# A change to a kernel

A Trainium2 kernel in raw Bass. Each change is traced through the code before it is run; then its result is given, and at the end why.

## The inputs

From the reference program:

~~~python
D_MODEL = 1024
BATCH = 1
SEQ = 256
DEPTH = 2
MEM_LEN = 256
HEAD_DIM = 64
EPS = 1e-6
A_WIDTH = D_MODEL // 2
A_HEADS = A_WIDTH // HEAD_DIM
MOBA_BLOCK = 256
MOBA_TOPK = 3
MOBA_QCHUNK = 64
B_HEADS = 4
B_VW = D_MODEL // 4
B_DV = B_VW // B_HEADS
B_DK = B_DV // 2
B_KW = B_HEADS * B_DK
GATE_RANK = 16
GATE_TEMP = 16.0
GLA_CHUNK = 64
M_WIDTH = D_MODEL // 4
M_HEADS = 4
M_DH = M_WIDTH // M_HEADS
IN_SPLITS = (A_WIDTH, A_WIDTH, A_WIDTH, A_WIDTH,
             B_KW, B_KW, B_VW, B_VW, GATE_RANK,
             M_WIDTH, M_WIDTH)
IN_PROJ = sum(IN_SPLITS)
CHUNK = 64
N_MIXERS = 2
D_FF = 256 * ((8 * D_MODEL // 3 + 255) // 256)
RMS_EPS = 1e-6
L2_EPS = 1e-6
SC_WIDTH = 3
GDN_HEAD_DIM = 128
GDN_K_HEADS = D_MODEL // 128
GDN_V_HEADS = 2 * GDN_K_HEADS
GDN_KEY_DIM = GDN_K_HEADS * GDN_HEAD_DIM
GDN_VAL_DIM = GDN_V_HEADS * GDN_HEAD_DIM
GDN_CONV_WIDTH = 4
GDN_CONV_DIM = 2 * GDN_KEY_DIM + GDN_VAL_DIM
GDN_IN_DIM = GDN_CONV_DIM + GDN_VAL_DIM + 2 * GDN_V_HEADS
def setup_inputs(seed=0):
    out = dict(first_inputs(seed))
    for name, value in second_inputs(seed + 1).items():
        if name != "x":
            out[name + "_2"] = value
    return out
def setup_inputs(seed=0):
    import zlib
    import numpy as np
    out = dict(_drawn_inputs(seed))
    spreads = {}
    factors = {'g_q_moba': 8.0,
     'g_k_moba': 8.0,
     'b_gate_up': 2.892,
     'g_gla_out': 5.729,
     'g_mem': 8.0,
     'g_q_mem': 8.0,
     'g_k_mem': 8.0,
     'gdn_dt_bias_2': 64.0,
     'gdn_norm_w_2': 35.909,
     'gdn_a_log_2': 8.0}
    for name, (base, spread) in spreads.items():
        noise = np.random.default_rng([zlib.crc32(name.encode()), seed]).standard_normal(out[name].shape)
        drawn = base * np.exp(spread * noise) if base else spread * noise
        out[name] = __import__('jax').numpy.asarray(drawn.astype(out[name].dtype))
    for name, factor in factors.items():
        out[name] = (out[name] * factor).astype(out[name].dtype)
    return out
~~~

## The kernel

This version passes the check below. Parts that the changes do not touch are left out, as marked.

~~~python
import math
import numpy as np
import concourse.bass as bass
from concourse import mybir
from contextlib import ExitStack
F32 = mybir.dt.float32
F32R = mybir.dt.float32r
BF16 = mybir.dt.bfloat16
U8 = mybir.dt.uint8
ACT = mybir.ActivationFunctionType
ALU = mybir.AluOpType
AX = mybir.AxisListType
P = 128
# ... lines 14 to 21 left out
class Chain:
    def __init__(self, eng, sem):
        self.eng, self.sem, self.n = eng, sem, 0
# ... lines 25 to 32 left out
class Signal:
    def __init__(self, sem, base):
        self.sem, self.base = sem, base
    def __call__(self, n):
        return self.sem, self.base + n
class Net:
    def __init__(self, nc, ctx, dram):
# ... lines 40 to 52 left out
        self.x_hi = self.sb("x_hi", [P, KT, T], F32R)
        self.x_lo = self.sb("x_lo", [P, KT, T], F32R)
# ... lines 55 to 70 left out
        self.M = [self.ps(f"M{i}") for i in range(2)]
        self.raw_full = [self.sem(f"raw_full{i}") for i in range(RING)]
        self.w_hi_ready = self.sem("w_hi_ready")
        self.w_lo_ready = self.sem("w_lo_ready")
        self.unit_used = self.sem("unit_used")
        self.act_chain = self.sem("act_chain")
# ... lines 77 to 82 stand in the diff
        self.rows_turned = self.sem("rows_turned")
        self.cols_ready = self.sem("cols_ready")
        self.consts = self.sem("consts")
        self.x_halves = [self.sem(f"x_in{c}") for c in range(2)]
        self.out_done = self.sem("out_done")
# ... lines 88 to 91 left out
    def columns(self, ap, width=P, side=0):
        n, row = ap.shape[0], self.next_row[side]
        for at in range(0, P, width):
            self.row_loads[side == 2].append((self.rows[row:row + n, side, at:at + width], ap))
        self.next_row[side] += n
        assert self.next_row[side] <= P
        return self.cols[:, side, row:row + n]
    def vectors(self, name, l, width=P, side=0):
        if name not in self.booked:
            m = self.dram[name]
            self.booked[name] = self.columns(m.rearrange("l (k p) -> (l k) p", p=width), width, side)
        n = self.booked[name].shape[1] // self.dram[name].shape[0]
        return self.booked[name][:, l * n:(l + 1) * n]
    def sb(self, name, shape, dt=F32):
        t = self.ctx.enter_context(self.nc.sbuf_tensor(self.prefix + name, shape, dt))
        size = {BF16: 2, U8: 1}.get(dt, 4) * math.prod(shape[1:])
        if size % 64:
            self.ctx.enter_context(self.nc.sbuf_tensor(self.prefix + name + "_end", [P, 64 - size % 64], U8))
# ... lines 110 to 112 left out
    def ps(self, name):
        return self.ctx.enter_context(self.nc.psum_tensor(name, [P, 512], F32))
    def shared_sem(self, name, total=0):
        if name not in self.shared:
            self.shared[name] = [self.sem(name), 0]
        sem, base = self.shared[name]
        self.shared[name][1] += total
        return Signal(sem, base)
    def sem(self, name):
        return self.ctx.enter_context(self.nc.semaphore(name))
class Walk:
    def __init__(self, net, eng, chain_sem=None):
        self.net, self.eng, self.u = net, eng, 0
        self.chain = Chain(eng, chain_sem) if chain_sem is not None else None
    def load(self, dst_dims, src):
        u, net = self.u, self.net
# ... lines 129 to 142 left out
    def split_hi(self, half=None, half_done=None):
        net, v, act = self.net, self.u, self.eng
# ... lines 145 to 148 left out
        part = slice(n // 2 if half == 1 else 0, n // 2 if half == 0 else n)
# ... lines 150 to 152 left out
        ins = act.activation(net.w_hi[:, v % RING, part], net.raw[:, v % RING, part], ACT.Copy)
        if half != 0:
            ins.then_inc(net.w_hi_ready, 1)
        elif half_done is not None:
            ins.then_inc(half_done, 1)
    def split_lo(self, half=None, half_ready=None, half_done=None):
        net, v, dve = self.net, self.u, self.eng
# ... lines 160 to 163 left out
        part = slice(n // 2 if half == 1 else 0, n // 2 if half == 0 else n)
        if half_ready is None:
# ... lines 166 to 168 left out
        ins = dve.tensor_tensor(net.w_lo[:, v % RING, part], net.raw[:, v % RING, part],
                                net.w_hi[:, v % RING, part].bitcast(F32), ALU.subtract)
        if half != 0:
            ins.then_inc(net.w_lo_ready, 1)
        elif half_done is not None:
            ins.then_inc(half_done, 1)
    def piece(self, u, x_hi, x_lo, k0, nk, width, pieces, tt, c, ks, out, start, stop):
        net, pe = self.net, self.eng
        n = nk * pieces * width
        assert net.sizes[u] == n, (u, net.sizes[u], n)
        hi = net.w_hi[:, u % RING, 0:n].rearrange("p (k c n) -> p k c n", k=nk, c=pieces)
        lo = net.w_lo[:, u % RING, 0:n].rearrange("p (k c n) -> p k c n", k=nk, c=pieces)
        for k in ks:
            xh = x_hi[:, k0 + k, tt * P:(tt + 1) * P]
            xl = x_lo[:, k0 + k, tt * P:(tt + 1) * P]
# ... lines 184 to 187 left out
    def unit(self, x_hi, x_lo, k0, nk, width, banks, start, stop, pieces=1, quarter=None, ahead=0):
        net, u, pe = self.net, self.u + ahead, self.eng
# ... lines 190 to 193 left out
        for tt in range(TT) if quarter is None else [quarter // 2]:
            for c in range(pieces):
                ks = range(nk) if quarter is None else range(quarter % 2 * nk // 2, (quarter % 2 + 1) * nk // 2)
                mm = self.piece(u, x_hi, x_lo, k0, nk, width, pieces, tt, c, ks, banks[tt][c][:, 0:width],
# ... lines 198 to 202 left out
    def turned_unit(self, x_hi, x_lo, nk, width, bank, quarter):
        net, u, pe = self.net, self.u, self.eng
        n = nk * width
        assert net.sizes[u] == n, (u, net.sizes[u], n)
        hi = net.w_hi[:, u % RING, 0:n].rearrange("p (k n) -> p k n", k=nk)
        lo = net.w_lo[:, u % RING, 0:n].rearrange("p (k n) -> p k n", k=nk)
# ... lines 209 to 211 left out
        for k in range(quarter * nk // 4, (quarter + 1) * nk // 4):
            pe.matmul(out, hi[:, k, :], x_hi[:, k, :], start=k == 0, stop=False)
            pe.matmul(out, lo[:, k, :], x_hi[:, k, :], start=False, stop=False)
            mm = pe.matmul(out, hi[:, k, :], x_lo[:, k, :], start=False, stop=k == nk - 1)
# ... lines 216 to 218 left out
    def first_units(self, pre, banks):
        net, pe = self.net, self.eng
        for tt in range(TT):
            for h in range(2):
                pe.wait_ge(*pre.lo(pre.groups.index((tt, h)) + 1))
                for q in range(2):
# ... lines 225 to 227 left out
                    self.unit(net.x_hi, net.x_lo, 4 * h, 4, 512, banks, h == 0, h == 1, quarter=2 * tt + q,
                              ahead=h if tt == 0 else 0)
    def last_units(self, post, parts):
        net, pe = self.net, self.eng
        u = self.u
        for tt in range(TT):
            for n, (x_hi, x_lo, k0, ready) in enumerate(parts):
                if tt == 0:
                    pe.wait_ge(net.w_lo_ready, u + n + 1)
                    if ready is not None:
                        pe.wait_ge(*ready)
                for c in range(2):
                    mm = self.piece(u + n, x_hi, x_lo, k0, 2, 512, 2, tt, c, range(2), net.A[2 * tt + c][:, :],
                                    False, n == len(parts) - 1)
                    if n == len(parts) - 1 and (tt, c) != (1, 1):
                        mm.then_inc(post.bank_done.sem, 1)
                    if n == len(parts) - 1 and (tt, c) == (1, 0) and post.then is not None:
                        post.then.turn(pe, 0)
                        post.then.turn(pe, 1)
                if tt == 1:
# ... lines 248 to 254 stand in the diff
        if self.joined:
            self.groups = [(0, 0), (0, 1), (1, 0), (1, 1)]
# ... lines 257 to 264 stand in the diff
        self.x_hi = net.x_hi if x_hi is None else x_hi
        self.x_lo = net.x_lo if x_lo is None else x_lo
        self.banks = [net.G[0], net.G[1], net.M[0], net.M[1]]
    def part(self, m, n):
        tt, h = self.groups[n]
        return m[:, 4 * h:4 * h + 4, tt * P:(tt + 1) * P]
    def turn(self, pe, n):
        tt, h = self.groups[n]
        if self.joined:
            pe.wait_ge(*self.x_ready(n + 1))
        elif self.x_step:
            pe.wait_ge(*self.x_ready(self.x_step * (n // 2 + 1)))
        for k in range(4):
            mm = pe.transpose(self.banks[n][:, k * P:(k + 1) * P],
                              self.x[:, tt, (4 * h + k) * P:(4 * h + k + 1) * P], self.net.ident[:, :])
        mm.then_inc(self.turned.sem, 1)
# ... lines 281 to 286 stand in the diff
    def act(self, w):
        for n in range(4):
            self.round(w, n)
    def y(self, n):
        return self.net.tmp[:, n % 2, :].rearrange("p (k t) -> p k t", k=4)
    def gain(self, dve, n):
        tt, h = self.groups[n]
        dve.wait_ge(*self.turned(n + 1))
        if n >= 2:
            dve.wait_ge(*self.lo(n - 1))
        dve.tensor_tensor(self.y(n), self.banks[n][:, :].rearrange("p (k t) -> p k t", k=4),
                          self.g[:, 4 * h:4 * h + 4].unsqueeze(2).to_broadcast([P, 4, P]), ALU.mult)           .then_inc(self.gained.sem, 1)
    def rest(self, dve, n):
        dve.wait_ge(*self.hi(n + 1))
        dve.tensor_tensor(self.part(self.x_lo, n), self.y(n), self.part(self.x_hi, n).bitcast(F32),
                          ALU.subtract).then_inc(self.lo.sem, 1)
    def dve(self, w):
        dve = w.eng
        for n in range(4):
            self.gain(dve, n)
            if n:
                self.rest(dve, n - 1)
        self.rest(dve, 3)
        dve.wait_ge(*self.lo(4))
    def act_r(self, w, r=None):
        act, net = w.eng, self.net
        for tt in range(TT):
# ... lines 314 to 316 left out
        if r is not None:
# ... lines 318 to 321 left out
class Post:
    def __init__(self, net, name, g_row, scale, brow_free):
        self.net, self.g_row, self.scale, self.brow_free = net, g_row, scale, brow_free
        self.then = None
        self.loaded = net.shared_sem("post_brow", 16)
        self.squared = net.shared_sem("post_squared", 4)
        self.half_split = net.shared_sem("post_half_split", 1)
        self.bank_done = net.shared_sem("post_bank", 3)
        self.r_ready = net.shared_sem("post_r", 2)
        self.scaled = net.shared_sem("post_scaled", 4)
        self.x_ready = net.shared_sem("post_x", 4)
    def pool(self, pool):
        if self.brow_free is not None:
# ... lines 335 to 337 left out
        act, net = w.eng, self.net
# ... lines 339 to 344 left out
    def root(self, w, tt):
        act, net = w.eng, self.net
        act.wait_ge(*self.squared(2 * tt + 2))
        ss = net.post_ss[:, tt:tt + 1]
        w.chain(act.activation(ss, net.ss4[:, tt, 1:2], ACT.Copy, scale=1.0 / D, bias=EPS))
        w.chain(act.activation(ss, net.ss4[:, tt, 0:1], ACT.Ln, scale=1.0 / D, bias=ss))
        act.activation(net.post_r[:, tt:tt + 1], ss, ACT.Exp, scale=-0.5).then_inc(self.r_ready.sem, 1)
    def act(self, w):
# ... lines 353 to 359 left out
        if then is not None:
            then.round(w, 0)
        self.squares(w, 1, 0)
        if then is not None:
            then.round(w, 1)
        self.squares(w, 1, 1)
        self.root(w, 1)
        if then is not None:
            then.round(w, 2)
            then.round(w, 3)
    def weigh(self, dve, tt, c):
        net, bank = self.net, self.net.A[2 * tt + c][:, :]
        dve.wait_ge(*self.squared(2 * tt + c + 1))
        dve.scalar_tensor_tensor(out=bank, in0=bank, scalar=self.scale, in1=net.brow[:, c * 512:(c + 1) * 512],
                                 op0=ALU.mult, op1=ALU.mult).then_inc(self.scaled.sem, 1)
    def add(self, dve, tt):
        net = self.net
        dve.wait_ge(*self.r_ready(tt + 1))
        dve.wait_ge(*self.scaled(2 * tt + 2))
        for c in range(2):
            cols = net.x[:, tt, c * 512:(c + 1) * 512]
            dve.scalar_tensor_tensor(out=cols, in0=net.A[2 * tt + c][:, :], scalar=net.post_r[:, tt:tt + 1],
                                     in1=cols, op0=ALU.mult, op1=ALU.add).then_inc(self.x_ready.sem, 1)
    def dve(self, w):
# ... lines 384 to 390 left out
        if then is not None:
            then.gain(dve, 0)
            then.gain(dve, 1)
            then.rest(dve, 0)
            then.rest(dve, 1)
# ... lines 396 to 399 left out
        if then is not None:
            then.gain(dve, 2)
            then.gain(dve, 3)
            then.rest(dve, 2)
            then.rest(dve, 3)
            dve.wait_ge(*then.lo(4))
        dve.wait_ge(*self.x_ready(4))
class Ffn:
    def __init__(self, net, name, w_gu, w_dn, pre_g, post_row, before, brow_free):
        self.net, self.w_gu, self.w_dn = net, w_gu, w_dn
        self.steps = w_dn.shape[0] // 256
        self.pre = Pre(net, name, pre_g, before)
        self.post = Post(net, name, post_row, 0.5, brow_free)
        self.x_ready = self.post.x_ready
        self.clamped = net.shared_sem("ffn_gate", self.steps)
        self.gated = net.shared_sem("ffn_sigmoid", self.steps)
        self.hidden = net.shared_sem("ffn_hidden", self.steps)
        self.h_turned = net.shared_sem("ffn_h_turned", self.steps)
        self.h_hi = net.shared_sem("ffn_h_hi", self.steps)
        self.h_lo = net.shared_sem("ffn_h_lo", self.steps)
        last = self.steps - 1
        order = [("g", 0, 0), ("g", 0, 1), ("g", 1, 0), ("g", 1, 1), ("d", 0)]
        for j in range(2, last):
            order += [("g", j, 0), ("g", j, 1), ("d", j - 1)]
        order[-1:] = [("g", last, 0), ("g", last, 1), ("d", last - 2), ("d", last - 1), ("d", last)]
        self.order, u0 = order, len(net.sizes)
        self.unit_end = {unit: u0 + n + 1 for n, unit in enumerate(order)}
        net.sizes += [4 * 512] * len(order)
        self.post.end = u0 + len(order)
# ... lines 429 to 446 left out
    def banks(self, j):
# ... lines 448 to 453 left out
        net = self.net
# ... lines 455 to 459 left out
        net, pe = self.net, w.eng
        pe.wait_ge(*self.hidden(j + 1))
        bank = self.turn_bank(j)
# ... lines 463 to 468 left out
        net = self.net
        w.eng.wait_ge(*self.h_lo(j + 1))
        w.unit(self.hT_hi, self.hT_lo, 2 * (j % 2), 2, 512, [net.A[0:2], net.A[2:4]], j == 0, False, pieces=2)
    def pe(self, w):
        net, pe = self.net, w.eng
# ... lines 474 to 476 left out
        if self.pre.joined:
            pe.wait_ge(*self.pre.gained(4))
# ... lines 479 to 502 left out
    def hid_hi(self, w, j):
        act = w.eng
        act.wait_ge(*self.h_turned(j + 1))
        at = 2 * (j % 2)
        act.activation(self.hT_hi[:, at:at + 2, :], self.turn_bank(j)[:, :], ACT.Copy).then_inc(self.h_hi.sem, 1)
# ... lines 508 to 526 left out
        net, dve = self.net, w.eng
        dve.wait_ge(net.unit_used, self.unit_end["g", j, 1])
        for tt in range(TT):
# ... lines 530 to 533 left out
        net, dve = self.net, w.eng
        dve.wait_ge(*self.gated(j + 1))
        w.chain(dve.tensor_tensor(self.gs[:, :, :], self.z[:, :, :], self.e[:, :, :], ALU.mult))
        for tt in range(TT):
# ... lines 538 to 541 left out
    def hid_lo(self, w, j):
        dve = w.eng
        dve.wait_ge(*self.h_hi(j + 1))
        at = 2 * (j % 2)
        dve.tensor_tensor(self.hT_lo[:, at:at + 2, :], self.turn_bank(j)[:, :], self.hT_hi[:, at:at + 2, :].bitcast(F32),
                          ALU.subtract).then_inc(self.h_lo.sem, 1)
# ... lines 548 to 657 left out
class Block:
    def __init__(self, net, name, l, dram, gain, before):
        self.net, self.l, self.x_before, self.name = net, l, (before[0] if l else None), name
# ... lines 661 to 664 left out
        self.prev = self.next = None
        self.mem_g = net.vectors("g_mem", l, side=2)
        self.x_g = net.vectors("g_pre", l, side=2)
        self.before = before
# ... lines 669 to 679 left out
        s = lambda n, total: net.shared_sem(f"block_{n}", total)
        self.mem_loaded, self.small_loaded = s("mem_loaded", 16 if l else 0), s("small_loaded", 32)
# ... lines 682 to 709 left out
    def tensors(self, net):
# ... lines 711 to 715 left out
        self.cat = net.sb("cat", [P, TT, D])
# ... lines 717 to 733 left out
        with ExitStack() as alias:
            keep, net.ctx = net.ctx, alias
            self.mem_hi = net.sb("mem_hi", [P, KT, T], F32R)
            self.mem_lo = net.sb("mem_lo", [P, KT, T], F32R)
            net.ctx = keep
        self.QE = net.sb("QE", [P, 8, T])
        self.KE = net.sb("KE", [P, 8, T])
        self.src = {"mk": (self.y["mem"][:, :, 0:256], 4), "qm": (self.y["m"][:, :, 0:256], 4),
                    "qa": (self.y["qa"][:, :, :], 8), "ka": (self.y["ka"][:, :, :], 8),
                    "gla": (self.cat[:, :, 512:768], 4)}
        self.gate_src = {"b": (self.y["gb"][:, :, :], self.gate[:, :, 512:768]),
# ... lines 745 to 751 stand in the diff
    def pair(self, step):
        if step[0] == "levels":
            return [("level", 2 * int(step[1]) + one, step[2]) for one in range(2)]
        if step[0] == "scores":
            return [("score", int(step[1]) + one) for one in range(2)]
# ... lines 757 to 763 left out
    def pool(self, pool):
        net = self.net
        if self.x_before is not None:
            pool.wait_ge(*self.prev.misc_done(len(self.misc)))
            pool.dma_start(self.cat[:, :, :], self.mem_dram).then_inc(self.mem_loaded.sem, 16)
        if self.x_before is not None:
            pool.wait_ge(*self.prev.cat_part(4))
        pool.dma_start(self.w_gate[:, :], self.w_gate_up).then_inc(self.small_loaded.sem, 16)
        pool.dma_start(self.g_gla[:, :], self.g_gla_row.partition_broadcast(P)).then_inc(self.small_loaded.sem, 16)
    def sp(self, w):
        def cols(m, rows, at, width):
            return m[rows[0]:rows[1], at:at + width].rearrange("(k p) n -> p k n", p=P)
        for step in self.steps:
# ... lines 777 to 781 left out
            elif step[1] == "mem":
                if self.prev is None:
                    half = (slice(None), slice(None), slice(h * 512, (h + 1) * 512))
                    w.eng.dma_start(self.cat[half], self.mem_dram[half]).then_inc(w.net.mem_halves[h], 16)
                w.load([4, 512], cols(self.w_mem, (512 * h, 512 * h + 512), 0, 512))
                if h == 1 and self.prev is None:
                    for c in range(2):
                        half = (slice(None), slice(None), slice(c * 512, (c + 1) * 512))
# ... lines 790 to 795 left out
    def pe(self, w):
        net, pe = self.net, w.eng
# ... lines 798 to 805 left out
        def take_g(use):
            n = self.g_no(use)
            if n >= 2:
                before = self.g_uses[n - 2]
                if before[0] == "level":
                    pe.wait_ge(*self.levels_in(self.level_no(before)))
                elif before[1] >= HEADS_A:
                    pe.wait_ge(*self.probs(self.item_no(before[1]) + 1))
                else:
                    pe.wait_ge(*self.maxed(self.item_no(before[1]) + 1))
            return net.G[n % 2]
        for step in self.steps:
            kind = step[0]
            if kind == "mempre" and self.prev is None:
                pe.wait_ge(net.mem_halves[0], 16)
                self.mempre.turn(pe, 0)
                self.mempre.turn(pe, 1)
                pe.wait_ge(net.mem_halves[1], 16)
                self.mempre.turn(pe, 2)
                pe.wait_ge(net.cols_ready, 1)
                self.mempre.turn(pe, 3)
            elif kind == "nextmem" and self.next is not None:
                pe.wait_ge(*self.cat_lo(4))
                pe.wait_ge(*self.probs(len(self.items)))
# ... lines 830 to 836 stand in the diff
                        mm = pe.transpose(net.A[2][:, side * P:(side + 1) * P], net.rows[:, side, :], ident[:, :])
                    mm.then_inc(net.rows_turned, 1)
                self.xpre.pe(pe)
            elif kind == "unit":
                c, h, q = step[1], int(step[2]), int(step[3])
                i = 2 * self.evacs.index(c)
                if h == 0 and q % 2 == 0:
                    if i == 2 and q == 0 and self.prev is None:
# ... lines 845 to 847 left out
                    elif i + q == 0 and self.x_before is not None:
                        pe.wait_ge(*self.x_before(1))
                banks = [[net.A[i % 3]], [net.A[(i + 1) % 3]]]
                if c == "mem":
                    pe.wait_ge(*self.mempre.lo(self.mempre.groups.index((q // 2, h)) + 1))
                    w.unit(self.mem_hi, self.mem_lo, 4 * h, 4, 512, banks, h == 0, h == 1, quarter=q)
                elif c == "rb":
                    if q == 0:
                        pe.wait_ge(*self.xpre.lo(4))
                    w.turned_unit(net.x_hi, net.x_lo, KT, RANK, banks[0][0], q)
                elif c == "gb":
                    w.unit(net.x_hi, net.x_lo, 0, KT, CHUNKS[c][1], banks, True, True, quarter=q)
                else:
                    w.unit(net.x_hi, net.x_lo, 4 * h, 4, 512, banks, h == 0, h == 1, quarter=q)
# ... lines 862 to 887 left out
            elif kind == "levels":
# ... lines 889 to 891 left out
                if part < 2:
                    for n, lev in enumerate((range(0, 4), range(4, 7))[part]):
                        s = LEVELS[lev]
                        for t in range(TT):
                            tok = slice(t * P, (t + 1) * P)
                            for h, bank in heads:
                                rows = slice(DK_B * h, DK_B * (h + 1))
                                right = self.QE[rows, 1 + lev, tok]\
                                    .rearrange("p (b h r) -> p b h r", h=2, r=s)[:, :, 1, :]
                                mm = pe.matmul(bank[:, n * P + t * 64:n * P + (t + 1) * 64],
                                               self.KE[rows, 1 + lev, tok], right,
# ... lines 903 to 905 left out
                    if part == 1:
                        for h, bank in heads:
                            rows = slice(DK_B * h, DK_B * (h + 1))
# ... lines 909 to 911 left out
                else:
                    for t in range(TT):
                        tok = slice(t * P, (t + 1) * P)
                        for h, bank in heads:
                            rows = slice(DK_B * h, DK_B * (h + 1))
                            mm = pe.matmul(bank[:, tok], self.kbT[rows, tok], self.qbT[rows, tok],
# ... lines 918 to 920 left out
            elif kind == "glav":
# ... lines 922 to 924 left out
                cols = slice(256 + HD * h, 256 + HD * (h + 1))
# ... lines 926 to 933 left out
            elif kind == "scores":
# ... lines 935 to 944 left out
                for tt, (at, keys) in enumerate(spans):
                    for n, bank in heads:
                        rows = slice(HD * (n % 2), HD * (n % 2 + 1))
# ... lines 948 to 960 left out
            elif kind == "pv":
# ... lines 962 to 970 left out
                if n < HEADS_A:
                    pe.wait_ge(*self.evacuated(2 * self.evacs.index("va") + 2))
                    v, cols = self.y["va"], slice(HD * n, HD * (n + 1))
                    blocks = [[0], [1, 2]]
                else:
                    v, cols = self.y["mem"], slice(256 + HD * (n - HEADS_A), 256 + HD * (n - HEADS_A + 1))
# ... lines 977 to 983 left out
            elif kind == "cturn":
# ... lines 985 to 987 left out
                for kk in range(2):
                    for tt in range(TT):
                        k = 2 * grp + kk
                        mm = pe.transpose(bank[:, kk * T + tt * P:kk * T + (tt + 1) * P],
                                          self.cat[:, tt, k * P:(k + 1) * P], ident[:, :])
# ... lines 993 to 1004 left out
                       h == 1, h == 0, quarter=q, ahead=int(step in (("out", "0", "0", "0"), ("out", "0", "0", "2"))))
    def level_no(self, use):
        return [u for u in self.g_uses if u[0] == "level"].index(use) + 1
    def act(self, w):
        net, act = self.net, w.eng
# ... lines 1010 to 1021 stand in the diff
            elif kind == "xpre":
                if self.prev is None:
                    act.wait_ge(net.rows_turned, 2)
                    act.activation(net.cols[:, 0:2, :], net.A[2][:, 0:2 * P], ACT.Copy).then_inc(net.cols_ready, 1)
                    act.wait_ge(net.cols_ready, 2)
                self.xpre.act(w)
            elif kind == "rms":
                if step[1] == "mem":
                    self.mempre.act_r(w, self.r_mem)
# ... lines 1031 to 1035 left out
            elif kind == "evac":
# ... lines 1037 to 1041 left out
                if c == "rb":
                    act.activation(self.y_rb[:, :], net.A[i % 3][0:RANK, 0:T], ACT.Copy)\
# ... lines 1044 to 1047 left out
                for tt in range(TT):
                    act.activation(self.y[c][:, tt, :], net.A[(i + tt) % 3][:, 0:width], ACT.Copy,
# ... lines 1050 to 1058 left out
            elif kind in ("turn", "z", "pturn", "cturn"):
# ... lines 1060 to 1064 left out
                if kind == "cturn":
                    g = int(step[1])
                    act.activation(self.catT_hi[g][:, 2 * g:2 * g + 2, :], bank[:, :], ACT.Copy)\
                       .then_inc(self.misc_free.sem, 1)
                    continue
                if kind == "pturn":
                    n = int(step[1])
                    width = (3 if n < HEADS_A else 4) * P
                    ins = act.activation(self.PT[:, self.item_no(n) % 2, 0:width], bank[:, 0:width], ACT.Copy)
                elif kind == "z":
                    ins = act.activation(self.zb[:, :], bank[:, 0:T], ACT.Identity, bias=self.b_gate)
                elif step[1] == "qkb":
                    w.chain.mark(act.activation(self.qbT[:, :], bank[:, 0:T], ACT.Copy, scale=DK_B ** -0.5))
                    ins = act.activation(self.kbT[:, :], bank[:, T:2 * T], ACT.Copy)
                else:
# ... lines 1080 to 1082 left out
                    ins = act.activation(dst[:, first:first + 2, :], bank[:, :], ACT.Copy,
# ... lines 1084 to 1111 left out
            elif kind == "scores":
                for use in self.pair(step):
# ... lines 1114 to 1116 left out
                    for tt in range(TT):
                        if n < HEADS_A:
                            span = slice(0, P) if tt == 0 else slice(P, P + T)
                            src = self.Pb[:, i % 3, span]
                        else:
                            span = slice(tt * T, (tt + 1) * T)
# ... lines 1123 to 1132 left out
                n += 1
                if step[1] == c and (step[2] == "1" or c in ("gb", "rb")):
                    return n
    def dve(self, w):
        net, dve = self.net, w.eng
# ... lines 1138 to 1154 stand in the diff
            elif kind == "xpre":
                if self.prev is None:
                    dve.wait_ge(net.cols_ready, 2)
                self.xpre.dve(w)
            elif kind == "rms" and step[1] == "x":
# ... lines 1160 to 1164 left out
            elif kind == "norm1":
# ... lines 1166 to 1177 left out
                w.chain(dve.tensor_tensor(sq, src, src, ALU.mult))
# ... lines 1179 to 1181 left out
            elif kind == "norm2":
# ... lines 1183 to 1186 left out
                for tt in range(TT):
                    s = src[:, tt, :].rearrange("p (h d) -> p h d", d=HD)
                    r = self.ssh[:, i, tt * heads:(tt + 1) * heads].unsqueeze(2).to_broadcast([P, heads, HD])
                    ins = dve.tensor_tensor(s, s, r, ALU.mult)
# ... lines 1191 to 1193 left out
            elif step == ("turn", "rb"):
# ... lines 1195 to 1197 left out
                dve.tensor_tensor(self.rbT[:, :], self.y_rb[:, :], net.M[m % 2][0:RANK, 0:T], ALU.mult)\
                   .then_inc(self.misc_free.sem, 1)
            elif kind == "decay":
                dve.wait_ge(net.consts, net.masks_at)
                dve.wait_ge(*self.soft(1))
                w.chain(dve.scalar_tensor_tensor(out=self.soft_t[:, :], in0=self.zb[:, :], scalar=0.0,
                                                 in1=self.soft_t[:, :], op0=ALU.min, op1=ALU.subtract))
                w.chain(dve.tensor_tensor_scan(self.decay[:, :], self.ones[:, :], self.soft_t[:, :], 0.0,
                                               ALU.mult, ALU.add))
                for lev, s in enumerate([P] + LEVELS):
                    b = self.decay[:, :].rearrange("p (n s) -> p n s", s=2 * s)
                    mid = b[:, :, s - 1:s].to_broadcast([P, T // (2 * s), 2 * s])
                    ins = dve.tensor_tensor(self.KE[:, lev, :].rearrange("p (n s) -> p n s", s=2 * s),
                                            b, mid, ALU.subtract)
# ... lines 1212 to 1214 left out
            elif kind == "spread":
# ... lines 1216 to 1218 left out
                w.chain(dve.tensor_tensor(self.QE[:, :, :], self.KE[:, :, :],
                                          self.qbT[:, :].unsqueeze(1).to_broadcast(all_levels), ALU.mult))
                dve.tensor_tensor(self.KE[:, :, :], self.KE[:, :, :],
                                  self.kbT[:, :].unsqueeze(1).to_broadcast(all_levels), ALU.mult)\
# ... lines 1223 to 1228 left out
            elif kind == "gate2":
                y, g = self.gate_src[step[1]]
                dve.wait_ge(*self.sigm(self.gates.index(step[1]) + 1))
                w.chain(dve.tensor_tensor(g, g, y, ALU.mult))
# ... lines 1233 to 1256 left out
            elif kind == "gcopy":
                dve.wait_ge(*self.pv_done(1))
                dve.tensor_copy(self.cat[:, :, 512:768], net.A[3][:, :].rearrange("p (t n) -> p t n", t=TT))\
                   .then_inc(self.o_free.sem, 1)
                dve.wait_ge(*self.o_free(1))
            elif kind == "gfin":
                dve.wait_ge(*self.normed(self.norms.index("gla") + 1))
                for tt in range(TT):
                    o = self.cat[:, tt, 512:768].rearrange("p (h d) -> p h d", d=HD)
                    w.chain.mark(dve.tensor_tensor(
                        o, o, self.g_gla[:, :].unsqueeze(1).to_broadcast([P, HEADS_B, HD]), ALU.mult))
                w.chain.sync()
                dve.tensor_tensor(self.cat[:, :, 512:768], self.cat[:, :, 512:768],
                                  self.gate[:, :, 512:768], ALU.mult).then_inc(self.cat_part.sem, 1)
            elif kind == "scores":
                for use in self.pair(step):
# ... lines 1273 to 1277 left out
                    if n < HEADS_A:
                        logits = self.Pb[:, i % 3, 0:P + T]
                        slope = 2.0 ** (-8.0 * (n + 1) / HEADS_A)
                        w.chain(dve.scalar_tensor_tensor(out=logits, in0=net.neg_dist[:, :],
                                                         scalar=slope * HD ** 0.5, in1=bank[:, 0:P + T],
                                                         op0=ALU.mult, op1=ALU.add))
# ... lines 1284 to 1308 left out
            elif kind == "jgate":
# ... lines 1310 to 1313 left out
                dve.tensor_tensor(self.cat[:, :, at:at + 4 * HD], self.cat[:, :, at:at + 4 * HD],
                                  self.gate[:, :, at:at + 4 * HD], ALU.mult).then_inc(self.cat_part.sem, 1)
# ... lines 1316 to 1331 left out
class Conv:
    def __init__(self, net, name, dram, gain, before, brow_free):
        self.net = net
        s = lambda n: net.shared_sem(f"{name}_{n}")
        self.w_in, self.w_out = dram["sc_w_in_2"][0], dram["sc_w_out_2"][0]
        g = dram["norm_g_2"][0]
        self.pre = Pre(net, name, gain(g[2]), before)
        self.post = Post(net, name, g[3], 1.0, brow_free)
        self.x_ready = self.post.x_ready
        taps = dram["sc_conv_w_2"][0]
        self.width = taps.shape[0]
        self.taps = net.columns(taps.rearrange("j (k p) -> (j k) p", p=P))
        self.c_out, self.cv, self.b_out = s("c_out"), s("cv"), s("b_out")
        self.cv_turned, self.b_turned = s("cv_turned"), s("b_turned")
        self.tapped = s("tapped")
        self.y, self.y_hi_ready, self.y_lo_ready = s("y"), s("y_hi"), s("y_lo")
        self.u0 = len(net.sizes)
        net.sizes += [4 * 512] * 16
        self.post.end = self.u0 + 16
        steps = "unit:c:0:0 unit:c:0:1 c:0 unit:v:0:0 unit:v:0:1 cv:0 unit:b:0:0 turncv:0 unit:b:0:1 b:0 " \
                "unit:c:1:0 turnb:0 mul:0 unit:c:1:1 c:1 unit:v:1:0 unit:v:1:1 cv:1 unit:b:1:0 turncv:1 " \
                "unit:b:1:1 b:1 turnb:1 mul:1 out"
        self.steps = [tuple(x.split(":")) for x in steps.split()]
        self.chunks = [("c", 0), ("v", 0), ("b", 0), ("c", 1), ("v", 1), ("b", 1)]
# ... lines 1356 to 1371 left out
    def banks(self, n):
        A = self.net.A
        return (A[0], A[1]) if n % 2 == 0 else (A[2], A[3])
    def pe(self, w):
        net, pe = self.net, w.eng
        if not self.pre.joined:
            self.pre.pe(pe)
        for step in self.steps:
# ... lines 1380 to 1393 left out
            elif kind in ("turncv", "turnb"):
                half = int(step[1])
                src, banks, sem, ready = (self.cvs, net.G, self.cv_turned, self.cv) if kind == "turncv" \
# ... lines 1397 to 1416 left out
    def act(self, w):
        net, act = self.net, w.eng
        if not self.pre.joined:
            self.pre.act(w)
        for step in self.steps:
# ... lines 1422 to 1452 left out
            elif kind == "mul":
                half = int(step[1])
                for pair in range(2):
                    n = 2 * half + pair
                    act.wait_ge(*self.y(n + 1))
                    act.activation(self.y_hi[:, 2 * n:2 * n + 2, :], self.t[:, 2 * pair:2 * pair + 2, :],
                                   ACT.Copy).then_inc(self.y_hi_ready.sem, 1)
# ... lines 1460 to 1463 left out
    def dve(self, w):
        net, dve = self.net, w.eng
        if not self.pre.joined:
            self.pre.dve(w)
        for step in self.steps:
# ... lines 1469 to 1498 left out
            elif kind == "mul":
                half = int(step[1])
                for pair in range(2):
# ... lines 1502 to 1504 left out
                    dve.tensor_tensor(t, t, net.M[pair][:, :], ALU.mult).then_inc(self.y.sem, 1)
# ... lines 1506 to 1638 left out
class Gdn:
    def __init__(self, net, name, dram, gain, before, brow_free):
        self.net, self.name = net, name
        s = lambda n: net.shared_sem(f"{name}_{n}")
# ... lines 1643 to 1713 left out
        self.before = net.sb("gd_before", [P, P])
# ... lines 1715 to 1719 left out
            o_hi, o_lo = (net.sb(f"gd_o_{n}", [P, GV // 2, T], F32R) for n in ("hi", "lo"))
# ... lines 1721 to 1734 left out
        self.S = self.MT
        self.qs = self.Tm
    def pool(self, pool):
        net = self.net
# ... lines 1739 to 1750 left out
        def masked(m, g, lev):
            return pool.tensor_tensor(m, self.MT[g], net.level_f[:, lev, :].unsqueeze(1).to_broadcast([P, 4, P]),
                                      ALU.mult).then_inc(self.c_pool[g % 2].sem, 1)
# ... lines 1754 to 1787 left out
        sem, per = {"pe": (self.c_pe, 12), "act": (self.c_act, 10), "dve": (self.c_dve, 5),
                    "pool": (self.c_pool, 2)}[engine]
# ... lines 1790 to 1846 left out
    def take(self, eng, step):
        b = self.half_of(step)
        before = self.uses[b][:self.uses[b].index(step)]
        if before:
            by = self.released_by(before[-1])
            if by == "ot":
                eng.wait_ge(*self.o_lo_ready(int(before[-1][1]) + 1))
            elif by == "k_min":
                eng.wait_ge(*self.k_min(self.kks.index(before[-1][1:3]) + 1))
            else:
                sem = {"dve": self.bank_dve, "act": self.bank_act}[by][b]
                eng.wait_ge(*sem([self.released_by(x) for x in before].count(by)))
# ... lines 1859 to 1868 left out
        net, pe = self.net, w.eng
# ... lines 1870 to 1992 left out
        net = self.net
# ... lines 1994 to 2082 left out
    def act(self, w):
        net, act = self.net, w.eng
        if not self.pre.joined:
            self.pre.act(w)
        for step in self.steps:
# ... lines 2088 to 2096 left out
            elif kind == "evac":
# ... lines 2098 to 2103 left out
                if c == "ba":
                    act.activation(self.baT, net.A[0][0:32, 0:T], ACT.Copy).then_inc(self.evacuated.sem, 2)
# ... lines 2106 to 2110 left out
            elif kind == "ba":
# ... lines 2112 to 2130 left out
                elif step[1] == "1":
                    bank = self.written(act, step)
                    act.activation(self.G[:, :, :], bank[:, 0:TT * GV].rearrange("p (t h) -> p t h", t=TT),
                                   ACT.Copy).then_inc(self.bank_act[self.half_of(step)].sem, 1)
                    act.wait_ge(*self.bank_act[self.half_of(step)](self.reads(step)))
                    w.chain(act.activation(self.eG[:, :, :], self.G[:, :, :], ACT.Exp))
                    act.activation(self.neG[:, :, :], self.eG[:, :, :], ACT.Copy, scale=-1.0).then_inc(sem.sem, 1)
                elif step[1] == "2":
                    bank = self.written(act, step)
                    act.activation(self.tail[:, :], bank[:, T:T + GV], ACT.Copy).then_inc(self.bank_act[self.half_of(step)].sem, 1)
# ... lines 2141 to 2143 left out
            elif kind == "conv":
# ... lines 2145 to 2147 left out
                if n >= 2:
                    before = self.silus[n - 2]
                    if before[0][0] == "v":
                        act.wait_ge(*self.bank_act[part](self.reads(("vt",) + before)))
                    else:
                        act.wait_ge(*self.l2(self.norms.index(("norm",) + before) + 1))
# ... lines 2154 to 2217 left out
        net, act = self.net, w.eng
# ... lines 2219 to 2271 left out
    def dve(self, w):
        net, dve = self.net, w.eng
        if not self.pre.joined:
            self.pre.dve(w)
        for step in self.steps:
# ... lines 2277 to 2336 left out
            elif kind == "norm":
# ... lines 2338 to 2342 left out
                dve.scalar_tensor_tensor(out=dst, in0=self.t[:, half, :].rearrange("p k t -> p (k t)"),
                                         scalar=P ** -0.5 if c[0] == "q" else 1.0,
                                         in1=self.sg[:, half, :].rearrange("p k t -> p (k t)"),
                                         op0=ALU.mult, op1=ALU.mult).then_inc(self.l2.sem, 1)
# ... lines 2347 to 2430 left out
        net, dve = self.net, w.eng
# ... lines 2432 to 2434 left out
        sem = self.c_dve[i]
# ... lines 2436 to 2479 left out
def program(nc, dram, out, only=None):
    with ExitStack() as ctx:
        net = Net(nc, ctx, dram)
        x_in, out_t = dram["x"][0].rearrange("(t p) d -> p t d", p=P), out[0].rearrange("(t p) d -> p t d", p=P)
        phases, before, brow_free = [], (net.x_in, 1, "columns"), None
        def gain(ap):
            return net.columns(ap.rearrange("(k p) -> k p", p=P))
        plan = only or ["block0", "block1", "ffn00", "conv", "ffn01", "ffn10", "gdn", "ffn11"]
        for what in plan:
# ... lines 2489 to 2513 left out
            before = (ph.x_ready, 1, "columns" if what.startswith("block") else "tokens")
            phases.append(ph)
        net.late_loads = len(net.row_loads[0])
        block = ctx.enter_context(nc.Block())
        @block.sync
        def _(sp):
# ... lines 2520 to 2522 left out
            for n in range(4):
                sp.wait_ge(*before[0](n + 1))
# ... lines 2525 to 2574 left out
        def _(act):
# ... lines 2576 to 2581 left out
            act.activation(net.cols[:, 2, :], net.M[1][:, 0:P], ACT.Copy).then_inc(net.cols_ready, 1)
# ... lines 2583 to 2605 left out
def kernel(**inputs):
# ... lines 2607 to 2610 left out
    for name in INPUTS:
        arrays[f"in_{name}"] = np.ascontiguousarray(inputs[name])
        dram[name] = nc.dram_tensor(f"in_{name}", arrays[f"in_{name}"].shape, F32, kind="ExternalInput").ap()
# ... lines 2614 to 2616 left out
~~~

## The check

Each version is built for the chip and then run in the instruction-level simulator with its race detector on. The run must end, and the outputs must be finite and agree with the reference within bounds. A version can fail by a data race, a semaphore race, a deadlock, NaN or inf, wrong values, a read of memory that it has not written, or a refusal by the build. The simulator fills memory that was never written with NaN and refuses most reads of bytes that still belong to an earlier tile.

## Change 1, to the kernel above

~~~diff
--- before.py
+++ after.py
@@ -77,6 +77,7 @@
         self.dve_chain = self.sem("dve_chain")
         self.params = self.sem("params")
         self.first_params = self.sem("first_params")
+        self.mem_rounded = self.sem("mem_rounded")
         self.first_hi, self.first_lo = self.sem("first_hi"), self.sem("first_lo")
         self.mem_halves = [self.sem(f"mem_in{c}") for c in range(2)]
         self.rows_clear = self.sem("rows_clear")
@@ -248,7 +249,7 @@
                     mm.then_inc(net.unit_used, 1)
         self.u += len(parts)
 class Pre:
-    def __init__(self, net, name, g, before, x=None, x_hi=None, x_lo=None):
+    def __init__(self, net, name, g, before, x=None, x_hi=None, x_lo=None, direct=False):
         self.net, self.g = net, g
         self.x_ready, self.x_step, self.x_by = before
         self.joined = self.x_by == "tokens"
@@ -257,8 +258,8 @@
         else:
             self.groups = [(0, 0), (1, 0), (0, 1), (1, 1)]
         self.turned = net.shared_sem("pre_turned", 4)
-        self.gained = net.shared_sem("pre_gained", 4)
-        self.hi = net.shared_sem("pre_x_hi", 4)
+        self.gained = net.shared_sem("pre_gained", 0 if direct else 4)
+        self.hi = net.shared_sem("pre_x_hi", 0 if direct else 4)
         self.lo = net.shared_sem("pre_x_lo", 4)
         self.r_ready = net.shared_sem("pre_r", 1)
         self.x = net.x if x is None else x
@@ -281,6 +282,22 @@
     def pe(self, pe):
         for n in range(4):
             self.turn(pe, n)
+    def columns(self, n):
+        tt, h = self.groups[n]
+        for k in range(4):
+            at = 4 * h + k
+            yield k, at, slice(tt * P, (tt + 1) * P), self.banks[n][:, k * P:(k + 1) * P], self.g[:, at:at + 1]
+    def round_bank(self, act, n):
+        act.wait_ge(*self.turned(n + 1))
+        for k, at, tok, bank, g in self.columns(n):
+            ins = act.activation(self.x_hi[:, at, tok], bank, ACT.Copy, scale=g)
+        ins.then_inc(self.net.mem_rounded, 1)
+    def rest_bank(self, dve, n):
+        dve.wait_ge(self.net.mem_rounded, n + 1)
+        for k, at, tok, bank, g in self.columns(n):
+            ins = dve.scalar_tensor_tensor(out=self.x_lo[:, at, tok], in0=bank, scalar=g,
+                                           in1=self.x_hi[:, at, tok].bitcast(F32), op0=ALU.mult, op1=ALU.subtract)
+        ins.then_inc(self.lo.sem, 1)
     def round(self, w, n):
         w.eng.wait_ge(*self.gained(n + 1))
         w.eng.activation(self.part(self.x_hi, n), self.y(n), ACT.Copy).then_inc(self.hi.sem, 1)
@@ -745,7 +762,8 @@
                          "m": (self.y["m"][:, :, 256:512], self.gate[:, :, 768:1024]),
                          "a": (self.y["ga"][:, :, :], self.gate[:, :, 0:512])}
         n = self.name
-        self.mempre = Pre(net, f"{n}_mem", self.mem_g, (self.mem_loaded, 0, "columns"), self.cat, self.mem_hi, self.mem_lo)
+        self.mempre = Pre(net, f"{n}_mem", self.mem_g, (self.mem_loaded, 0, "columns"), self.cat, self.mem_hi, self.mem_lo,
+                          direct=not self.l)
         self.xpre = Pre(net, n, self.x_g, self.before)
         self.catT_hi = [net.x_hi, net.x_hi, self.mem_hi, self.mem_hi]
         self.catT_lo = [net.x_lo, net.x_lo, self.mem_lo, self.mem_lo]
@@ -830,7 +848,7 @@
                 pe.wait_ge(*self.next.mem_loaded(16))
                 self.next.mempre.pe(pe)
             elif kind == "xpre":
-                pe.wait_ge(*self.mempre.gained(4))
+                pe.wait_ge(*(self.mempre.gained(4) if self.prev is not None else self.mempre.lo(4)))
                 if self.prev is None:
                     pe.wait_ge(net.params, 16 * net.late_loads)
                     for side in range(2):
@@ -1010,12 +1028,12 @@
         for step in self.steps:
             kind = step[0]
             if kind == "mempre" and self.prev is None:
-                self.mempre.round(w, 0)
-                self.mempre.round(w, 1)
+                self.mempre.round_bank(act, 0)
+                self.mempre.round_bank(act, 1)
                 w.split_hi(0, net.first_hi)
                 w.split_hi(1)
-                self.mempre.round(w, 2)
-                self.mempre.round(w, 3)
+                self.mempre.round_bank(act, 2)
+                self.mempre.round_bank(act, 3)
                 w.split_hi()
             elif kind == "nextmem" and self.next is not None:
                 self.next.mempre.act(w)
@@ -1138,17 +1156,13 @@
         for step in self.steps:
             kind = step[0]
             if kind == "mempre" and self.prev is None:
-                self.mempre.gain(dve, 0)
-                self.mempre.gain(dve, 1)
-                self.mempre.rest(dve, 0)
-                self.mempre.rest(dve, 1)
+                self.mempre.rest_bank(dve, 0)
+                self.mempre.rest_bank(dve, 1)
                 w.split_lo(0, (net.first_hi, 1), net.first_lo)
                 w.split_lo(1)
-                self.mempre.gain(dve, 2)
-                self.mempre.gain(dve, 3)
-                self.mempre.rest(dve, 2)
+                self.mempre.rest_bank(dve, 2)
                 w.split_lo()
-                self.mempre.rest(dve, 3)
+                self.mempre.rest_bank(dve, 3)
                 dve.wait_ge(*self.mempre.lo(4))
             elif kind == "nextmem" and self.next is not None:
                 self.next.mempre.dve(w)
~~~

### Trace

1. Diff hunks, in order.
 - Hunk 1 adds the semaphore `mem_rounded`.
 - Hunk 2 adds the `direct` argument to `Pre`.
 - Hunk 3 books 0 instead of 4 in `pre_gained` and `pre_x_hi` for a direct Pre.
 - Hunk 4 adds `columns`, `round_bank` (ACT: banks G0, G1, M0, M1 to `x_hi`, scale `g`) and `rest_bank` (DVE: same banks, `g` and `x_hi` to `x_lo`).
 - Hunk 5 passes `direct=not self.l` for `mempre`.
 - Hunk 6 has PE at `xpre` wait on `mempre.lo(4)` in the first block.
 - Hunk 7 replaces four ACT `round` calls by `round_bank`.
 - Hunk 8 drops four DVE `gain` calls and replaces each `rest` by `rest_bank`.

2. Semaphore bases. Does the zero booking shift anything wrongly? `shared_sem` returns the current base and then adds the total. Block 0's mempre gets gained base 0 and adds 0, and its xpre also gets base 0 and adds 4. The direct mempre increments neither `gained` nor `hi`, so xpre's `gained(1..4)` means 1..4, which its own four increments meet. Block 1's mempre has `l=1`, is not direct, and still books 4. `turned` and `lo` keep 4 for mempre, and `rest_bank` increments `lo.sem` once per n, four in all. The counts agree.

3. `mem_rounded`: ACT increments once per bank, reaching 1, 2, 3, 4. DVE waits for n+1 = 1, 2, 3, 4. Only ACT increments it and nothing clears it, so each threshold has one meaning.

4. Deadlock. PE turns banks 0 and 1, then 2, then waits `cols_ready` 1 and turns 3. ACT does round_bank 0 and 1, split_hi(0), split_hi(1), then banks 2 and 3. DVE does rest_bank 0 and 1, split_lo(0), split_lo(1), rest_bank 2, split_lo, rest_bank 3. The third split_lo needs the third split_hi, which follows ACT's round_bank(3). That in turn needs only PE's turn 3, which needs `cols_ready` 1, incremented on ACT before the phases. DVE's third split_lo does not gate PE's turns. No printed cycle appears.

5. Bank reads on two engines. Can ACT and DVE read one bank together? DVE reads bank n only after `mem_rounded` n+1, which rides on ACT's last of four activations. ScalarE's queue is strict FIFO, so the fourth completion follows the first three. ACT is then done with its four reads of bank n. No collision follows.

6. Bank reuse by xpre. PE formerly waited `gained(4)`, when DVE had read all banks. Now `mempre.lo(4)` covers DVE's last reads, and these follow ACT's reads through `mem_rounded` 4. The transposes into G0..M1 are ordered after both readers.

7. Removed waits: `gain` for n>=2 waited `lo(n-1)` to protect `tmp`. The new path does not touch `tmp`. The `hi(n+1)` wait is replaced by `mem_rounded`. PE's mem units still wait `mempre.lo(index+1)`, which follows both x_lo and x_hi.

8. Operand rules. For the DVE op, in0 is [128,128] fp32 in PSUM, in1 is SBUF and the scalar is [128,1] fp32 in SBUF. One tensor input from PSUM is allowed. Both SBUF operands start in partition 0. For ACT, `scale=g` is a [128,1] pointer operand, which ACTIVATE accepts. Shapes match: `x_hi[:, at, tok]` is [128,128] and so is the bank slice.

9. Values: hi = round(x*g) in F32R and lo = x*g - hi, the same decomposition as before. No accuracy loss is visible.

10. `g`, the new read on ACT. Who writes it? `self.mem_g = net.vectors("g_mem", l, side=2)`, a slice of `net.cols[:, 2, :]`. Its writer is `act.activation(net.cols[:, 2, :], net.M[1][:, 0:P], ACT.Copy).then_inc(net.cols_ready, 1)`, on ACT itself. Formerly only DVE read these bytes in this phase. Now ACT reads them as `scale` in `round_bank(act, 0)`.

11. Does anything order that read after the write completes? `round_bank` waits only `self.turned(n + 1)`. For n=0 that comes from PE's turn 0, which waits `mem_halves[0]` 16, a DMA of `cat`. Turns 1 and 2 add nothing on `cols_ready`. PE's `pe.wait_ge(net.cols_ready, 1)` sits before turn 3, so only n=3 is ordered through it. The printed ACT wait, `act.wait_ge(net.cols_ready, 2)`, stands in the later `xpre` step.

12. Does ACT's own order suffice? The Trainium skill's VectorE page reports that a same-engine read-after-write without a semaphore can be stale, including a ScalarE accumulator output used as the next op's `scale`. The kernel treats ACT likewise: `root` wraps such pairs in `w.chain(...)`, and `xpre` waits on ACT's own `cols_ready` increment. FIFO issue therefore does not close this.

13. Lines just after the `cols[:, 2, :]` write are left out. A wait on `cols_ready` 1 could stand there, but the passing ACT code had no printed reader of side 2 in this phase, and no hunk adds one. DVE's `rest_bank` is unaffected: its wait on `mem_rounded` follows ACT's `cols` write in FIFO completion.

14. Weighing. Counts, banks, operands and values hold. The one open place is ACT reading `net.cols[:, 2, ...]` as scale for banks 0 to 2 with no printed wait on its own write. If no unseen wait covers it, the race detector would be expected to report it at the first `round_bank`, before any value check. The forecast is a data race on `cols`, moderated by the unprinted lines.

Verdict before the run: it fails with a data race (chance of passing: 42 in 100).

### Result

The version passed the check. It also gave the right result on a Trainium2 chip.

## Why change 1 passed

A near version failed with a data race:

~~~text
PsumBankConflict: PSUM bank conflict (core 0): DVE READ(G0) and the earlier Activation READ(G0) both use PSUM bank 4, partitions 0-31, and nothing orders them: the earlier instruction is Activation instruction #7 and engine DVE is only synchronized with Activation instructions through #4.
Prior Instruction I-1103 : ACT Activation out=[dt.float32r@block0_mem_hi_set+768:[[2048, 128], [1, 128]]] in=[dt.float32@G0_set+384:[[512, 128], [1, 128]], 0, dt.float32@cols_set+259:[[384, 128], [1, 1]], 0] func=ActivationFunctionType.Copy  update:S[mem_rounded]++1
[cut]
~~~

From that version to this one:

~~~diff
--- before.py
+++ after.py
@@ -291,8 +291,9 @@
         act.wait_ge(*self.turned(n + 1))
         for k, at, tok, bank, g in self.columns(n):
-            act.activation(self.x_hi[:, at, tok], bank, ACT.Copy, scale=g).then_inc(self.net.mem_rounded, 1)
+            ins = act.activation(self.x_hi[:, at, tok], bank, ACT.Copy, scale=g)
+        ins.then_inc(self.net.mem_rounded, 1)
     def rest_bank(self, dve, n):
+        dve.wait_ge(self.net.mem_rounded, n + 1)
         for k, at, tok, bank, g in self.columns(n):
-            dve.wait_ge(self.net.mem_rounded, 4 * n + k + 1)
             ins = dve.scalar_tensor_tensor(out=self.x_lo[:, at, tok], in0=bank, scalar=g,
                                            in1=self.x_hi[:, at, tok].bitcast(F32), op0=ALU.mult, op1=ALU.subtract)
~~~

The easiest place to break is the bank that ACT and DVE now both read. `round_bank` issues four activations on one bank, and `rest_bank` issues four DVE reads of the same bank. The ScalarE increment `ins.then_inc(self.net.mem_rounded, 1)` stands after the loop, so it rides on the fourth activation, and `dve.wait_ge(self.net.mem_rounded, n + 1)` holds DVE until ACT has finished with bank n.

The near version incremented per activation and let DVE wait for `4 * n + k + 1`. For n=0, k=0 that is 1, so DVE could read the first quarter of G0 while ACT still read the rest. The message fits. I-1103 reads `G0_set+384` and writes offset 768 of `mem_hi`, which is k=3. It is Activation #7, while DVE is synchronized only through #4, three activations earlier, so k=0. The message does not print the DVE instruction; it is likely the first of `rest_bank`.

The deciding rule is that two engines may not be in one bank and quadrant together. The message shows it for two reads; the PSUM skill page says the same and adds that disjoint columns collide too. Before the change only DVE read the transposes of `mempre` in these banks, in `gain`, so the question did not arise for them.

The trace in hindsight. Steps 10 to 12 state the open place fairly; steps 13 and 14 gave it the wrong weight. The new ACT read of `cols` as `scale` was a fair question, and step 12 rightly refused to let FIFO issue close it. Step 13 then took "no printed reader of side 2" as grounds to expect no wait after `then_inc(net.cols_ready, 1)`. The lines that follow it are not printed. The pass shows that the checker saw no race there; a left-out wait is the likely reason, and the printed code does not settle it. An open place was turned into the leading forecast.

Step 5 had reached the real risk and closed it with the right line. It called ACT's completions ordered on the strength of the FIFO queue; the page states FIFO for the queue, and the message counts Activation instructions the same way, through #4. Step 13 leans on the same completion order when it calls DVE's read of `g` unaffected. Steps 2, 3 and 6 recount correctly: bases 0, thresholds 1 to 4, and `lo(4)` in place of `gained(4)`. The trace named no second fault.

To carry over. When a second engine starts reading a PSUM bank piece by piece, check that its first wait covers the other engine's last access to the bank in the quadrants it reads, not only the piece it needs.
